# A change to a kernel

A Trainium2 kernel in Tile for eight cores. Each change is traced through the code before it is run; then its result is given, and at the end why.

## The inputs

From the reference program:

~~~python
D_MODEL = 1024
BATCH = 1
SEQ = 256
DEPTH = 2
GRID_W = 64
CTX_LEN = 256
EPS = 1e-6
ROPE_THETA = 10000.0
Q_BLOCK = 128
N_MOD = 6
CHUNK = 128
A_GROUPS = 4
A_WIDTH = 512
A_HEAD = A_WIDTH // A_GROUPS
B_WIDTH = 512
POOL_WINDOWS = (2, 4, 8, 16)
B_GROUP = B_WIDTH // len(POOL_WINDOWS)
AB_IN = 2 * A_WIDTH + B_WIDTH
AB_OUT = A_WIDTH + B_WIDTH
HEAD_DIM = 64
C_HEADS = 8
C_KV_HEADS = 2
C_Q = C_HEADS * HEAD_DIM
C_KV = C_KV_HEADS * HEAD_DIM
D_HEADS = 8
D_NOPE = 64
D_ROPE = 32
D_V = 64
Q_RANK = 384
KV_RANK = 256
OFF_KC = C_Q
OFF_VC = OFF_KC + C_KV
OFF_CQ = OFF_VC + C_KV
OFF_CKV = OFF_CQ + Q_RANK
OFF_KR = OFF_CKV + KV_RANK
CD_IN = OFF_KR + D_ROPE
CD_OUT = C_HEADS * HEAD_DIM + D_HEADS * D_V
D_FF = 2816
N_EXPERTS = 8
TOP_K = 2
D_FF_EXPERT = 2816
kernel_name = "hybrid_diffusion_prefix_trunk"
_drawn_inputs = setup_float32
def setup_float32(seed: int = 0) -> dict:
    key = jax.random.key(0)
    ks = iter(jax.random.split(key, 32))
    n_even = (DEPTH + 1) // 2
    n_odd = DEPTH // 2
    D = D_MODEL
    def nrm(shape, scale):
        return scale * jax.random.normal(next(ks), shape, jnp.float32)
    def gain(shape):
        return 1.0 + 0.1 * jax.random.normal(next(ks), shape, jnp.float32)
    return {
        "x": nrm((BATCH, SEQ, D), 1.0),
        "c": nrm((BATCH, D), 1.0),
        "ctx": nrm((BATCH, CTX_LEN, D), 1.0),
        "c_ctx": nrm((D,), 1.0),
        "ada_w": nrm((DEPTH, D, N_MOD * D), D ** -0.5),
        "ada_b": nrm((DEPTH, N_MOD * D), 0.02),
        "ab_w_in": nrm((n_even, D, AB_IN), D ** -0.5),
        "a_v_gain": gain((n_even, A_WIDTH)),
        "a_w_s": nrm((n_even, A_GROUPS, CHUNK, CHUNK), CHUNK ** -0.5),
        "a_b_s": gain((n_even, A_GROUPS, CHUNK)),
        "b_w_pool": nrm((n_even, len(POOL_WINDOWS), B_GROUP, B_GROUP), B_GROUP ** -0.5),
        "b_scale": gain((n_even, B_WIDTH)),
        "ab_w_out": nrm((n_even, AB_OUT, D), AB_OUT ** -0.5),
        "ffn_w_gate": nrm((n_even, D, D_FF), D ** -0.5),
        "ffn_w_up": nrm((n_even, D, D_FF), D ** -0.5),
        "ffn_w_down": nrm((n_even, D_FF, D), D_FF ** -0.5),
        "cd_w_in": nrm((n_odd, D, CD_IN), D ** -0.5),
        "c_q_gain": gain((n_odd, HEAD_DIM)),
        "c_k_gain": gain((n_odd, HEAD_DIM)),
        "d_cq_gain": gain((n_odd, Q_RANK)),
        "d_ckv_gain": gain((n_odd, KV_RANK)),
        "d_w_uq": nrm((n_odd, Q_RANK, D_HEADS * (D_NOPE + D_ROPE)), Q_RANK ** -0.5),
        "d_w_ukv": nrm((n_odd, KV_RANK, D_HEADS * (D_NOPE + D_V)), KV_RANK ** -0.5),
        "cd_w_out": nrm((n_odd, CD_OUT, D), CD_OUT ** -0.5),
        "moe_router": nrm((n_odd, D, N_EXPERTS), D ** -0.5),
        "moe_w_gate": nrm((n_odd, N_EXPERTS, D, D_FF_EXPERT), D ** -0.5),
        "moe_w_up": nrm((n_odd, N_EXPERTS, D, D_FF_EXPERT), D ** -0.5),
        "moe_w_down": nrm((n_odd, N_EXPERTS, D_FF_EXPERT, D), D_FF_EXPERT ** -0.5),
        "final_gain": gain((D,)),
    }
def setup_float32(seed=0):
    import zlib
    import numpy as np
    out = dict(_drawn_inputs(seed))
    spreads = {}
    factors = {'c_q_gain': 8.0, 'c_k_gain': 7.016, 'd_cq_gain': 3.794}
    for name, (base, spread) in spreads.items():
        noise = np.random.default_rng([zlib.crc32(name.encode()), seed]).standard_normal(out[name].shape)
        drawn = base * np.exp(spread * noise) if base else spread * noise
        out[name] = __import__('jax').numpy.asarray(drawn.astype(out[name].dtype))
    for name, factor in factors.items():
        out[name] = (out[name] * factor).astype(out[name].dtype)
    return out
def setup_inputs():
    return {k: jnp.asarray(v).astype(jnp.bfloat16) for k, v in setup_float32(0).items()}
~~~

## The kernel

This version passes the check below. Parts that the changes do not touch are left out, as marked.

~~~python
import numpy as np
import concourse.bass as bass
from concourse import mybir
BF = mybir.dt.bfloat16
F32 = mybir.dt.float32
H = mybir.dt.float16
I32 = mybir.dt.int32
ACT = mybir.ActivationFunctionType
OP = mybir.AluOpType
AX = mybir.AxisListType
G = [list(range(8))]
A8 = ("core_a", "core_b", "hbm")
EPS = 1e-6
NE = 8
FS = 352
MT = [(0, 128), (128, 128), (256, 96)]
MX = [0, 128, 224]
def input_shard_spec():
    return {
        "ada_w": (None, None, A8),
        "ada_b": (None, A8),
        "a_w_s": (None, None, ("core_b", "hbm"), None),
# ... lines 23 to 30 left out
def _pool_table():
    t = np.zeros((8, 96, 4, 64), np.float32)
    for r in range(8):
        s = min(max(32 * r - 8, 0), 208)
        for g, w in enumerate((2, 4, 8, 16)):
            for i in range(32):
                pos = 32 * r + i
# ... lines 38 to 42 left out
                for v in range(2):
                    t[r, 48 * v + pos - s, g, 32 * v + i] -= 1.0
    return t
def _rope(rot):
    ax = rot // 2
    t = np.arange(256)
    inv = 10000.0 ** (-np.arange(0, ax, 2, dtype=np.float32) / ax)
    ang = np.concatenate([(t // 64)[:, None] * inv, (t % 64)[:, None] * inv], -1).astype(np.float32)
    return np.cos(ang), np.sin(ang)
def _rope_table():
    out = np.zeros((8, 64, 192), np.float32)
    cc, sc = _rope(64)
    cd, sd = _rope(32)
    for r in range(8):
# ... lines 57 to 62 left out
        out[r, 32:, 128:160] = 1.0
    return out
def kernel(tc, ins, outs):
    nc = tc.nc
    V, S, T, P = nc.vector, nc.scalar, nc.tensor, nc.gpsimd
# ... lines 68 to 72 left out
    def sbpool(name, **kw):
        p = tc.sbuf_pool(name=name, bufs=1, **kw)
        es.append(p)
        return p.__enter__()
    wp = sbpool("wts")
    pers = sbpool("pers")
    cur = [pers]
    def phase(name):
        if cur[0] is not pers:
            es.pop().__exit__(None, None, None)
        cur[0] = sbpool(name, reuse_waits="tile") if name else pers
    psp = tc.psum_pool(name="ps", bufs=8)
    pp = psp.__enter__()
    def bank(dt=F32):
        return pp.tile([128, 512 if dt == F32 else 1024], dt, name="bank", tag="bank")
    PERS = set("cm zero iota1 iotaf eps dum xc s16a s16b vrow rtb gqk rtr ident triu onesD ones1 ct cth sil silf vec mine0 mine1 mt0 mt1 mods0 mods1 "
               "sc1_0 sc2_0 sc1_1 sc2_1 xT tmp sq hN rb h2 h1 rtf hb hm lg top nv0 ex".split())
    nrs = [0]
    def table(f, src=None):
        return S.activation(dum[:], eps[0:1, 0:1] if src is None else src, f, bias=eps[0:1, 0:1], scale=0.0)
    def rsq(dst, src, after=None):
        nrs[0] += 1
        t = at(list(dst.shape), F32, f"rsq{nrs[0]}")
        i = S.activation(t[:], src, ACT.Sqrt, bias=eps[0:dst.shape[0], 0:1])
        if after is not None:
            tc.add_manual_dep(i.ins, after.ins.name, NOSYNC, reason="table order")
        V.reciprocal(dst, t[:])
    def wt(shape, off, name, dt=BF):
        return wp.tile(shape, dt, name=name, tag=name, offset=off)
    def at(shape, dt, name, **kw):
        return (pers if name in PERS else cur[0]).tile(shape, dt, name=name, tag=name, **kw)
# ... lines 104 to 111 left out
    NOSYNC = mybir.DependencyInfo(mybir.DependencyClass.NoSync, mybir.DependencyReason.DATA)
    SYNC = mybir.DependencyInfo(mybir.DependencyClass.Sync, mybir.DependencyReason.DATA)
    gate = [None]
    depth = [2]
    def ldw(out, in_):
        i = ld(out=out, in_=in_)
        if gate[0] is not None:
            tc.add_manual_dep(i.ins, gate[0].ins.name, SYNC, reason="bulk load behind the exchange")
        if len(bulk) >= depth[0]:
            tc.add_manual_dep(i.ins, bulk[-depth[0]].ins.name, SYNC, reason="bulk load depth")
        bulk.append(i)
    def lds(out, in_):
        i = ld(out=out, in_=in_)
        tc.add_manual_dep(i.ins, bulk[-1].ins.name, NOSYNC, reason="small load behind the bulk load")
    xd, cd_ = ins["x"], ins["ctx"]
    vrow = at([96, 128], BF, "vrow")
    def lds2(out, in_):
        lds(out, in_)
    la = nc.scalar.dma_start
    GU = 11328
    DN = 6144
# ... lines 133 to 143 left out
    def kp(src):
        return src.rearrange("(k p) n -> p k n", p=128)
    ada = ins["ada_w"]
    cm = at([128, 256], H, "cm")
# ... lines 148 to 150 left out
    def rows(p):
        return nc.s_assert_within(32 * p - 8 + 8 * ((7 - p) // 7) - 8 * (p // 7), 0, 208), nc.s_assert_within(128 * (p // 4), 0, 128)
    def own(p):
        return nc.s_assert_within(8 - 8 * ((7 - p) // 7) + 8 * (p // 7), 0, 16)
    def vload(a, b, src, q=nc.sync.dma_start):
        q(out=vrow[a:b, :], in_=src.rearrange("(k p) -> k p", p=128))
# ... lines 157 to 165 left out
    for q, p, src, tt in chunks:
        q(out=tt[:], in_=src[0, bass.ds(rows(p)[1], 128), :])
    ldw(out=w_ada0[:, 4:8, :], in_=kp(ada[0, 512:1024, :]))
    for v, (q, p, src, tt) in enumerate(chunks):
        q(out=th[48 * v:48 * v + 48, :], in_=src[0, bass.ds(rows(p)[0], 48), :])
    win = ins["ab_w_in"]
    def ld_in(i):
        for h in range(2):
            ldw(out=w_in[i][:, 4 * h:4 * h + 4, :], in_=kp(win[0, 512 * h:512 * h + 512, 512 * i:512 * i + 512]))
    w_gu = [wt([128, 16 * FS], e * GU, f"w_gu{e}") for e in range(NE)]
    w_dn = [wt([128, 3, 1024], 8 * GU + e * DN, f"w_dn{e}") for e in range(NE)]
    def ld_down(dst, src):
        ldw(out=dst[:, 0:2, :], in_=src[0:256, :].rearrange("(m p) n -> p m n", p=128))
        ldw(out=dst[0:96, 2, :], in_=src[256:352, :])
    def ld_gu(es_, parts=(0, 1)):
        for e in es_:
            for a in parts:
                nm = ("moe_w_gate", "moe_w_up")[a]
                ldw(out=w_gu[e][:, 8 * FS * a:8 * FS * a + 8 * FS].rearrange("p (k n) -> p k n", k=8), in_=kp(ins[nm][0, e]))
    ld_in(1)
    idh = cm[:, 0:128]
    ident = at([128, 128], BF, "ident")
    V.tensor_copy(ident[:], cm[:, 0:128])
    triu = at([128, 128], BF, "triu")
    onesD = at([128, 128], BF, "onesD")
    V.memset(onesD[:], 1.0 / 1024)
    zero = at([128, 128], BF, "zero")
    V.memset(zero[:], 0.0)
    ones1 = at([128, 128], BF, "ones1")
    V.memset(ones1[:], 1.0)
    iota1 = at([128, 256], BF, "iota1")
    P.iota(iota1[:], [[1, 256]], base=1, channel_multiplier=0, allow_small_or_imprecise_dtypes=True)
    iotaf = at([128, 512], H, "iotaf")
    P.iota(iotaf[:], [[1, 512]], base=1, channel_multiplier=0, allow_small_or_imprecise_dtypes=True)
    vt_ps = bank(BF)
    T.transpose(vt_ps[:, 0:16], vrow[0:16, :], ident[0:16, 0:16])
# ... lines 202 to 217 left out
    V.tensor_copy(vec[:, 0:28], vr_ps[:, 0:28])
    vgain, bscale, fgain = vec[:, 32:36], vec[:, 36:40], vec[:, 40:48]
    def warm(n, after, bk_=None):
        ps = bank() if bk_ is None else bk_
        for i in range(n):
            m_ = T.matmul(ps[:], zero[:], iotaf[:], start=True, stop=True)
            tc.add_manual_dep(m_.ins, after.ins.name, SYNC, reason="clock keep-alive")
    mis = []
    def ada_mods(l, w):
        ps = bank()
        pv = ps[:, 0:24].rearrange("p (i v) -> p i v", v=4)
        T.matmul(ps[:, 0:24], zero[:], iotaf[:, 0:24], start=True, stop=False, skip_group_check=True)
        for k in range(8):
            for i in range(6):
                T.matmul(pv[:, i, :], w[:, k, 128 * i:128 * i + 128], sil[:, k, :], start=False, stop=(k == 7), skip_group_check=True)
        m = at([128, 6, 2], F32, f"mine{l}")
        t = at([128, 6, 2], F32, f"mt{l}")
        vb = vec[:, 16 + 6 * l:22 + 6 * l].unsqueeze(2).to_broadcast([128, 6, 2])
        V.tensor_add(t[:], pv[:, :, 2:4], vb)
        mi = V.tensor_add(m[:], pv[:, :, 0:2], t[:])
# ... lines 238 to 240 left out
        M = every[:].rearrange("p r (i v) -> p (r i) v", v=2)
# ... lines 242 to 244 left out
        V.tensor_scalar_add(sc2[:], M[:, 32:40, :], 1.0)
        return dict(sh1=M[:, 0:8, :], sc1=sc1, g1=M[:, 16:24, :], sh2=M[:, 24:32, :], sc2=sc2, g2=M[:, 40:48, :])
    def xchg(out, in_, src=None, **kw):
        with tc.collective(replica_groups=G, shared_outs=[out], sems=1) as cc:
            (recv,) = cc.sems
            inc = cc.remote_dma_broadcast_einops(out, in_, remote_sem=recv, **kw)
            gate[0] = src or cc.last_trigger
            cc.wait_inc(recv, inc, acquire=[out])
    def xchg2(outs_, ins_, src=None, **kw):
        with tc.collective(replica_groups=G, shared_outs=[o[:] for o in outs_], sems=2) as cc:
            incs = [cc.remote_dma_broadcast_einops(o[:], i, remote_sem=r, **kw) for o, i, r in zip(outs_, ins_, cc.sems)]
            gate[0] = src or cc.last_trigger
            for o, r, n in zip(outs_, cc.sems, incs):
                cc.wait_inc(r, n, acquire=[o[:]])
    def gather(out, in_, pat, src=None, **kw):
        xchg(out, in_, src, repeat=pat, **kw)
    def a2a(out, in_, src=None, pat="R p S f -> S p R f"):
        xchg(out, in_, src, rearrange=pat)
# ... lines 263 to 266 left out
    def msq(i):
        t, n = tiles[i]
        return S.activation(junk[0:n, :], t[0:n, :], ACT.Square, scale=1.0 / 32, accum_out=ms[0:n, i:i + 1])
    msq(0)
    msq(1)
# ... lines 272 to 294 left out
    def token_t(i):
# ... lines 296 to 298 left out
        tc.add_manual_dep(ti.ins, mis[0].ins.name, NOSYNC, reason="modulation vectors first")
        pst = bank(H)
        pv = pst[:].rearrange("p (k t) -> p k t", k=8)
        for k in range(8):
            T.transpose(pv[:, k, 0:n], tn[0:n, 128 * k:128 * k + 128], idh[0:n, 0:n])
        if i:
            S.copy(out=hCH[i][:], in_=pv[:, :, 0:n])
        else:
            V.tensor_copy(hCH[i][:], pv[:, :, 0:n])
    token_t(0)
# ... lines 309 to 321 left out
    def mod1(ap, k, v, eng):
        sc, sh = m0["sc1"][:, k, v:v + 1], m0["sh1"][:, k, v:v + 1]
        if eng == 2:
            P.tensor_scalar(ap, ap, sc, sh, OP.mult, OP.add)
        elif eng:
            S.activation(ap, ap, ACT.Identity, bias=sh, scale=sc)
        else:
            V.tensor_scalar(ap, ap, sc, sh, OP.mult, OP.add)
    for v in range(2):
# ... lines 331 to 346 left out
    for g in range(4):
        for k in range(8):
            T.matmul(pu[:, g, :], w_in[0][:, k, 128 * g:128 * g + 128], hH[:, k, :, bass.ds(oT_, 32)], start=(k == 0), stop=(k == 7), skip_group_check=True)
    ug = at([128, 4, 64], F32, "ug")
    ugi = S.activation(ug[:], pu, ACT.Gelu)
# ... lines 352 to 369 left out
    for g in range(4):
        T.matmul(ppv[:, g, :], zb[:, 128 * g:128 * g + 128], pt[:, g, :], start=True, stop=True, skip_group_check=True)
    pool_t = at([128, 4, 64], H, "pool_t")
    S.copy(out=pool_t[:], in_=ppv)
# ... lines 374 to 378 left out
    for g in range(4):
        for v in range(2):
            T.matmul(psv[:, g, v, :], vg[v][:, 128 * g:128 * g + 128], wsv[:, v, g, :], start=True, stop=True, skip_group_check=True)
    sb = at([128, 4, 2, 32], F32, "sb")
    for g in range(4):
        V.scalar_tensor_tensor(sb[:, g], psv[:, g], vgain[:, g:g + 1], bsb[:, g, :].unsqueeze(1).to_broadcast([128, 2, 32]), OP.mult, OP.add)
    V.tensor_mul(cat[:, 0:4, :], sb[:].rearrange("p g v t -> p g (v t)"), ug[:])
    psy = bank()
    pyv = psy[:, 0:256].rearrange("p (g t) -> p g t", g=4)
    for g in range(4):
        T.matmul(pyv[:, g, :], wpl[:, g, :], pool_t[:, g, :], start=True, stop=True, skip_group_check=True)
    V.tensor_mul(cat[:, 4:8, :], pyv, bscale.unsqueeze(2).to_broadcast([128, 4, 64]))
    tmp = at([128, 8, 64], F32, "tmp")
    def vb(a):
        return a.unsqueeze(3).to_broadcast([128, 8, 2, 32])
    def v4(a):
        return a.rearrange("p k (v t) -> p k v t", v=2)
    last = [None]
    sq = at([128, 8, 64], BF, "sq")
    hN = at([128, 8, 64], F32, "hN")
    xc = at([128, 8, 64], F32, "xc")
    rb = at([128, 64], F32, "rb")
    def resid(pss_, g, n=64, sc=None, st=None, np_=4, out=None, sh=None, wm=(0, 0)):
        st = bank() if st is None else st
        w = 8 // np_
        def bc(a, q):
            if n == 64:
                return a[:, q, :].unsqueeze(3).to_broadcast([128, q.stop - q.start, 2, 32])
            return a[:, q, 0:1].to_broadcast([128, q.stop - q.start, 32])
        def v4(a, q):
            return a[:, q, 0:n].rearrange("p k (v t) -> p k v t", v=2) if n == 64 else a[:, q, 0:n]
        for h in range(0, 8, w):
            q = slice(h, h + w)
            pv = pss_[h // 4][:, 0:4 * n].rearrange("p (k t) -> p k t", k=4)
            z = slice(h % 4, h % 4 + w)
            V.tensor_mul(v4(tmp, q), v4(pv, z), bc(g, q))
            last[0] = V.tensor_add(xT[:, q, 0:n], xT[:, q, 0:n], tmp[:, q, 0:n])
            si = S.activation(sq[:, q, 0:n], xT[:, q, 0:n], ACT.Square)
            for k in range(h, h + w):
                T.matmul(st[:, 0:n], onesD[:], sq[:, k, 0:n], start=(k == 0), stop=(k == 7))
            if wm[h // 4] and h % 4 == 4 - w:
                warm(wm[h // 4], si)
        V.tensor_mul(v4(xc, slice(0, 8)), v4(xT, slice(0, 8)), bc(sc, slice(0, 8)))
        rsq(rb[:, 0:n], st[:, 0:n])
        for h in (0, 4):
            q = slice(h, h + 4)
            last[0] = V.tensor_mul(hN[:, q, 0:n], xc[:, q, 0:n], rb[:, 0:n].unsqueeze(1).to_broadcast([128, 4, n]))
            if sh is not None:
                last[0] = V.tensor_add(v4(hN if out is None else out, q), v4(hN, q), bc(sh, q))
    pm2 = [bank(), bank()]
    for b_ in pm2:
        T.matmul(b_[:, 0:256], zero[:], iotaf[:, 0:256], start=True, stop=False, skip_group_check=True)
    for kh in (0, 4):
        for j in range(8):
            for k in range(kh, kh + 4):
                T.matmul(pm2[j // 4][:, 64 * (j % 4):64 * (j % 4) + 64], w_out[:, k, 128 * j:128 * j + 128], cat[:, k, :], start=False, stop=(k == 7), skip_group_check=True)
    h2 = at([128, 8, 64], H, "h2")
    resid(pm2, m0["g1"], 64, m0["sc2"], out=h2, sh=m0["sh2"], wm=(0, 9))
    table(ACT.Silu, rb[0:1, 0:1])
    warm(4, last[0])
    phase("ph_ffn")
    H2 = [at([128, 8, 256], H, f"H2{h}") for h in range(2)]
# ... lines 441 to 451 left out
    gqk = at([64, 4, 64], BF, "gqk")
    for i, nm in enumerate(("c_q_gain", "c_k_gain")):
        g = ins[nm][0:1, :].flatten().partition_broadcast(64)
        lds(gqk[:, 2 * i, :], g)
# ... lines 456 to 461 left out
    sg = at([128, 512], F32, "sg")
    for m, (o, n) in enumerate(MT):
        pg, pu_ = bank(), bank()
        for w, ps in ((w_fg, pg), (w_fu, pu_)):
# ... lines 466 to 469 left out
    table(ACT.Sqrt, fact[0:1, 2, 0:1])
    m1 = ada_mods(1, w_ada1)
    part = [at([128, 8, 4, 64], H, f"part{h}") for h in range(2)]
    fr = [at([128, 8, 256], H, f"fr{h}") for h in range(2)]
    psf = []
    for hf in range(2):
        for j in range(4 * hf, 4 * hf + 4):
            ps = bank()
            for m, (o, n) in enumerate(MT):
                T.matmul(ps[:], w_fd[0:n, m, 128 * j:128 * j + 128], fact[0:n, m, :], start=(m == 0), stop=(m == 2))
            src = ps[:].rearrange("p (s t) -> p s t", s=8)
            if j % 2:
                pi = S.copy(out=part[hf][:, :, j % 4, :], in_=src)
            else:
                V.tensor_copy(part[hf][:, :, j % 4, :], src)
    xchg2(fr, [p[:].rearrange("p s j t -> p s (j t)") for p in part], src=pi, rearrange="R p S f -> S p R f")
    co = ins["cd_w_out"][0]
    ldw(out=w_co[0:64, :, :], in_=co[0:512, :].rearrange("(r p) n -> p r n", p=64))
    ldw(out=w_co[64:128, :, :], in_=co[512:1024, :].rearrange("(r p) n -> p r n", p=64))
    ld_gu(range(0, 2))
    for hf in range(2):
        ps = bank()
        for r in range(8):
            T.matmul(ps[:, 0:256], idh, fr[hf][:, r, :], start=(r == 0), stop=(r == 7))
        psf.append(ps)
        if hf == 0:
            warm(3, pi)
    phase("ph_l1")
    tabs = at([64, 2, 10, 64], H, "tabs")
    for h0, hn, gi in ((0, 8, 0), (8, 2, 2)):
        for z in range(2):
            P.tensor_mul(tabs[:, z, h0:h0 + hn, :], rtb[:, 64 * z:64 * z + 64].unsqueeze(1).to_broadcast([64, hn, 64]),
                         gqk[:, gi + z, :].unsqueeze(1).to_broadcast([64, hn, 64]))
    vr3 = bank(BF)
    T.transpose(vr3[:, 0:13], vrow[64:77, :], ident[64:77, 64:77])
    V.tensor_copy(vec[:, 40:53], vr3[:, 0:13])
    h1 = at([128, 8, 64], H, "h1")
    resid(psf, m0["g2"], 64, m1["sc1"], np_=2, out=h1, sh=m1["sh1"], wm=(4, 6))
    rtf = at([128, 8, 8], F32, "rtf")
    ci = P.tensor_copy(rtf[:], rtr[:])
    tc.add_manual_dep(ci.ins, last[0].ins.name, NOSYNC, reason="late load")
    zp = []
    for a, b in ((1152, 1440), (768, 1152), (512, 768), (0, 512)):
        ps = bank()
        for k in range(8 if a else 4):
            T.matmul(ps[0:64, 0:b - a], h1[:, k, :], w_cd[:, k, a:b], start=(k == 0), stop=(k == 7))
        zp.append(ps)
# ... lines 517 to 532 left out
    def qk_norm(z, a, b):
        qi[0] = S.activation(sqz[:, a:b, :], z, ACT.Square, scale=0.125)
        V.tensor_reduce(st1[:, a:b], sqz[:, a:b], AX.X, OP.add)
        rsq(st1[:, a:b], st1[:, a:b])
        V.tensor_mul(zn[:, a:b], z, st1[:, a:b].unsqueeze(2).to_broadcast([64, b - a, 64]))
        V.tensor_mul(sqr[:, a:b, 0:32], zn[:, a:b, 32:64], tabs[:, 1, a:b, 0:32])
        V.tensor_mul(sqr[:, a:b, 32:64], zn[:, a:b, 0:32], tabs[:, 1, a:b, 32:64])
        V.tensor_mul(zn[:, a:b], zn[:, a:b], tabs[:, 0, a:b])
    qk_norm(zC[:, 0:128].rearrange("p (h d) -> p h d", d=64), 8, 10)
    P.tensor_add(pk[:, :, 64:128].rearrange("p (a b) d -> p a b d", a=2), zn[:, 8:10].unsqueeze(2).to_broadcast([64, 2, 4, 64]),
                 sqr[:, 8:10].unsqueeze(2).to_broadcast([64, 2, 4, 64]))
    pst = bank(H)
    pv = pst[:].rearrange("p (k t) -> p k t", k=16)
    for k in range(5):
        T.transpose(pv[:, k, :], cn[:, 128 * k:128 * k + 128], idh[0:64, 0:64])
    for k in range(4, 8):
        T.matmul(zD, h1[:, k, :], w_cd[:, k, 0:512], start=False, stop=(k == 7))
    cnT = at([128, 5, 64], H, "cnT")
    V.tensor_mul(cnT[:], pv[:, 0:5, :], vec[:, 48:53].unsqueeze(2).to_broadcast([128, 5, 64]))
    qd = []
    for a in range(2):
# ... lines 554 to 570 left out
    ci = S.copy(out=pk[:, :, 128:192].rearrange("p (a b) d -> p a b d", a=2),
           in_=zC[:, 128:256].rearrange("p (a d) -> p a d", a=2).unsqueeze(2).to_broadcast([64, 2, 4, 64]))
    tc.add_manual_dep(ci.ins, qi[0].ins.name, NOSYNC, reason="norms first")
    qr = at([64, 8, 2, 32], F32, "qr")
    qs = at([64, 8, 32], F32, "qs")
    def rt(a, b):
        return rtb[:, a:b].unsqueeze(1).to_broadcast([64, 8, b - a])
    for a in range(2):
        q4 = slice(4 * a, 4 * a + 4)
        S.copy(out=qs[:, q4], in_=qd[a][:, :, 64:96])
        S.copy(out=pk[:, q4, 192:256], in_=qd[a][:, :, 0:64])
    P.tensor_mul(qr[:, :, 0, 0:16], qs[:, :, 16:32], rt(160, 176))
    P.tensor_mul(qr[:, :, 0, 16:32], qs[:, :, 0:16], rt(176, 192))
    P.tensor_mul(qr[:, :, 1, :], qs[:], rt(128, 160))
    ri_ = V.tensor_add(pk[:, :, 256:288], qr[:, :, 0, :], qr[:, :, 1, :])
    tc.add_manual_dep(ri_.ins, ai.ins.name, NOSYNC, reason="last on the path")
    for a in range(2):
        q4 = slice(4 * a, 4 * a + 4)
        S.copy(out=pk[:, q4, 384:448], in_=kvp[a][:, :, 64:128])
        pi = S.copy(out=pk[:, q4, 288:352], in_=kvp[a][:, :, 0:64])
    rk = at([64, 8, 448], H, "rk")
    ti = table(ACT.Exp, pk[0:1, 7, 288:289])
    a2a(rk[:], pk[:], src=ri_)
    warm(8, pi)
    ld_gu([2, 3])
    ld_gu([4], [0])
    v2 = at([128, 4, 128], H, "v2")
    for i, vo in enumerate((128, 384)):
        for b in range(2):
            P.tensor_copy(v2[64 * b:64 * b + 64, :, 64 * i:64 * i + 64], rk[:].rearrange("p (c b) f -> p c b f", b=2)[:, :, b, vo:vo + 64])
    pq = bank(H)
    for r in range(8):
        T.transpose(pq[:, 64 * r:64 * r + 64], rk[:, r, 0:128], idh[0:64, 0:64])
    qT = [at([64, 256], H, "qT0"), at([96, 256], H, "qT1")]
    kT = [at([64, 512], H, "kT0"), at([96, 512], H, "kT1")]
    V.tensor_copy(qT[0][:].rearrange("p (r t) -> p r t", r=8), pq[0:64, 0:512].rearrange("p (r t) -> p r t", r=8)[:, :, 0:32])
    S.copy(out=kT[0][:], in_=pq[64:128, 0:512])
    pq, pk_ = bank(H), bank(H)
    for r in range(8):
        T.transpose(pq[0:96, 32 * r:32 * r + 32], rk[0:32, r, 192:288], idh[0:32, 0:32])
    for r in range(8):
        T.transpose(pk_[0:96, 64 * r:64 * r + 64], rk[:, r, 288:384], idh[0:64, 0:64])
    V.tensor_copy(qT[1][:], pq[0:96, 0:256])
    S.copy(out=kT[1][:], in_=pk_[0:96, 0:512])
    oT = at([128, 8, 32], H, "oT")
    mx = at([128, 4], F32, "mx")
    sm = at([128, 4], F32, "sm")
    pr = [at([128, 512], H, f"pr{c}") for c in range(4)]
    prT = [at([128, 4, 128], H, f"prT{c}") for c in range(4)]
    scs = []
    prev = [None]
    def score(c):
        i, b = c // 2, c % 2
        sc = (64, 96)[i] ** -0.5
        ps = bank()
        T.matmul(ps[:], qT[i][:, 128 * b:128 * b + 128], kT[i][:], start=True, stop=True)
        scs.append(ps)
        r_ = V.tensor_reduce(mx[:, c:c + 1], ps[:], AX.X, OP.max)
        if prev[0] is not None:
            tc.add_manual_dep(r_.ins, prev[0].ins.name, NOSYNC, reason="softmax order")
        m_ = prev[0] = V.tensor_scalar_mul(mx[:, c:c + 1], mx[:, c:c + 1], -sc)
        e_ = S.activation(pr[c][:], ps[:], ACT.Exp, bias=mx[:, c:c + 1], scale=sc, accum_out=sm[:, c:c + 1])
        return e_, m_
    e0, m1_ = score(0)
    e1, _ = score(1)
    score(2)
    score(3)
    pso = bank()
    for c in range(4):
        i, b = c // 2, c % 2
        V.reciprocal(sm[:, c:c + 1], sm[:, c:c + 1])
        V.tensor_scalar_mul(pr[c][:], pr[c][:], sm[:, c:c + 1])
        pt_ = bank(H)
        for r in range(4):
            T.transpose(pt_[:, 128 * r:128 * r + 128], pr[c][:, 128 * r:128 * r + 128], idh)
        if b:
            S.copy(out=prT[c][:].rearrange("p r q -> p (r q)"), in_=pt_[:, 0:512])
        else:
            V.tensor_copy(prT[c][:].rearrange("p r q -> p (r q)"), pt_[:, 0:512])
        for r in range(4):
            T.matmul(pso[64 * i:64 * i + 64, 128 * b:128 * b + 128], v2[:, r, 64 * i:64 * i + 64], prT[c][:, r, :], start=(r == 0), stop=(r == 3), skip_group_check=True)
        if b:
            oi = V.tensor_copy(oT[64 * i:64 * i + 64].rearrange("p r t -> p (r t)"), pso[64 * i:64 * i + 64, 0:256])
    ro = at([128, 8, 32], H, "ro")
    table(ACT.Sqrt, prT[3][0:1, 0, 0:1])
    a2a(ro[:], oT[:], src=oi)
    ld_gu([4], [1])
    ld_gu([5])
    pm2 = [bank(), bank()]
    for j in range(8):
        for r in range(8):
            T.matmul(pm2[j // 4][:, 32 * (j % 4):32 * (j % 4) + 32], w_co[:, r, 128 * j:128 * j + 128], ro[:, r, :], start=(r == 0), stop=(r == 7), skip_group_check=True)
    resid(pm2, m1["g1"], 32, m1["sc2"], sh=m1["sh2"])
    table(ACT.Exp, rb[0:1, 0:1])
    psl = bank()
    for k in range(8):
        T.matmul(psl[0:32, 0:8], hN[:, k, 0:32], rtf[:, k, :], start=(k == 0), stop=(k == 7))
    hb = at([128, 8, 32], H, "hb")
    S.copy(out=hb[:], in_=hN[:, :, 0:32])
    pst = bank(H)
    for k in range(8):
        T.transpose(pst[0:32, 128 * k:128 * k + 128], hb[:, k, :], idh)
    hm = at([32, 1032], H, "hm")
    S.copy(out=hm[:, 0:512], in_=pst[0:32, 0:512])
    S.copy(out=hm[:, 512:1024], in_=pst[0:32, 512:1024])
    lg = at([32, 8], F32, "lg")
    V.tensor_copy(lg[:], psl[0:32, 0:8])
    top = at([32, 8], F32, "top")
    V.max(top[:], lg[:])
    nv0 = at([32, 2], F32, "nv0")
    V.tensor_scalar_mul(nv0[:, 0:1], top[:, 0:1], -1.0)
    ex = at([32, 8], F32, "ex")
    S.activation(ex[:], lg[:], ACT.Exp, bias=nv0[:, 0:1])
    V.scalar_tensor_tensor(lg[:], lg[:], top[:, 1:2], ex[:], OP.is_ge, OP.mult)
    V.tensor_reduce(nv0[:, 1:2], lg[:], AX.X, OP.add)
    V.reciprocal(nv0[:, 1:2], nv0[:, 1:2])
    hi = V.tensor_scalar_mul(hm[:, 1024:1032], lg[:], nv0[:, 1:2])
    table(ACT.Silu, hm[0:1, 1024:1025])
    phase("ph_moe")
    hall = at([128, 2, 1032], H, "hall")
    gather(hall[:], hm[:], "R (p b) f -> S (R p) b f", sizes={"b": 2}, src=hi)
    depth[0] = 4
    def ld_dn(e):
        src = ins["moe_w_down"][0, e]
        ldw(out=w_dn[e][:, 0:2, :], in_=src[0:256, :].rearrange("(m p) n -> p m n", p=128))
        ldw(out=w_dn[e][:, 2, :], in_=src[224:352, :])
    for e in range(2):
        ld_dn(e)
    ld_gu([6])
    for e in range(2, 4):
        ld_dn(e)
    ld_gu([7])
    for e in range(4, 8):
        ld_dn(e)
    psp.__exit__(None, None, None)
    with tc.psum_pool(name="mps", bufs=1) as mp:
        bk = [mp.tile([128, 512], F32, name=f"bk{i}", tag=f"bk{i}") for i in range(8)]
        def half(i):
            return bk[i][:].rearrange("p (a n) -> p a n", a=2)
        sgm = [at([128, 256], F32, f"sgm{i}") for i in range(2)]
        for i in (2, 3):
            V.memset(bk[i][:], 0.0)
            P.memset(sgm[i - 2][:], 0.0)
        for i in (4, 5, 6, 7):
            T.matmul(bk[i][:], zero[:], iotaf[:], start=True, stop=True)
        mk = at([128, 2, 8], BF, "mk")
        V.tensor_scalar(mk[:], hall[:, :, 1024:1032], 0.0, None, OP.is_gt)
        rkp = bk[0][:, 0:24].rearrange("p (a e) -> p a e", a=3)
        T.matmul(rkp[:, 2, :], ones1[:], mk[:, 0, :], start=True, stop=False, skip_group_check=True)
        T.matmul(rkp[:, 2, :], ones1[:], mk[:, 1, :], start=False, stop=True, skip_group_check=True)
        T.matmul(rkp[:, 0, :], triu[:], mk[:, 0, :], start=True, stop=True, skip_group_check=True)
        T.matmul(rkp[:, 1, :], ones1[:], mk[:, 0, :], start=True, stop=False, skip_group_check=True)
        T.matmul(rkp[:, 1, :], triu[:], mk[:, 1, :], start=False, stop=True, skip_group_check=True)
        ri = at([1, 16], I32, "ri")
        V.tensor_scalar(ri[:, 0:8], rkp[0:1, 2, :], 1.0, 256.0, OP.max, OP.min)
        r1 = at([128, 2, 8], F32, "r1")
        V.scalar_tensor_tensor(r1[:], rkp[:, 0:2, :], 1.0, mk[:], OP.add, OP.mult)
        cnt = at([128, 8], F32, "cnt")
        cnti = V.tensor_copy(cnt[:], rkp[:, 2, :])
        smt = at([128, 4, 256], H, "smt")
        yc = [at([128, 2, 768], H, f"yc{i}") for i in range(4)]
        sub = tc.sbuf_pool(name="sub1", bufs=1, reuse_waits="tile")
        cur[0] = sub.__enter__()
        pe_t = [at([128, 2, 256], BF, f"pe{e}") for e in range(4)]
        mul = [None]
        yc0 = [None]
        def onehot(e):
            for b in range(2):
                i = V.tensor_scalar(pe_t[e % 4][:, b, :], iota1[:], r1[:, b, e:e + 1], None, OP.is_equal)
                if mul[0] is not None:
                    tc.add_manual_dep(i.ins, mul[0].ins.name, NOSYNC, reason="after the product")
        onehot(0)
        gt = at([128, 2, 8], F32, "gt")
        mkf = at([128, 2, 8], F32, "mkf")
        cum = at([128, 9], F32, "cum")
        V.memset(cum[:, 0:1], 0.0)
        one8 = at([128, 8], F32, "one8")
        V.memset(one8[:], 1.0)
        V.tensor_tensor_scan(cum[:, 1:9], one8[:], cnt[:], 0.0, OP.mult, OP.add)
        V.tensor_scalar_min(ri[:, 8:16], cum[0:1, 0:8], 512.0)
        onehot(1)
        why = "the counts are clamped to 1..256 and the starts to 0..512 just before the load"
        def vals(eng, a, b, hi):
            return nc.values_load_multi_w_load_instructions(ri[0:1, a:b], engines=[eng], min_val=1 if a == 0 else 0, max_val=hi,
                                                            skip_runtime_bounds_check_because=why)[1]
        ET = mybir.EngineType
        regs = {}
        for nm, eng, et in (("pe", T, ET.PE), ("act", S, ET.Activation), ("dve", V, ET.DVE)):
            ns = vals(et, 0, 8, 256)
            for h in (0, 4):
                pat = [[(1, v)] if nm == "pe" else [(1, v), (256, 2)] for v in ns[h:h + 4]]
                for z in range(0, 4, 4 if nm == "pe" else 2):
                    w = 4 if nm == "pe" else 2
                    eng.move_shape([eng.shape_register(h + z + q) for q in range(w)], pat[z:z + w])
            regs[nm] = [eng.shape_register(q) for q in range(8)]
            if nm == "act":
                for h in (0, 4):
                    eng.move_shape([eng.shape_register(8 + h + q) for q in range(4)], [[(1, v)] for v in ns[h:h + 4]])
                regs["act1"] = [eng.shape_register(8 + q) for q in range(8)]
        ost = vals(ET.DVE, 8, 16, 512) + vals(ET.Activation, 8, 16, 512)
        hg = [at([128, 8, 256], BF, f"hg{i}") for i in range(2)]
        fa = at([128, NE, 3, 256], BF, "fa")
        def gather_mm(e, j):
            pb = half(j % 2)
            for a in range(2):
                k = 2 * j + a
                for b in range(2):
                    T.matmul(pb[:, a, :].shape_from_register(regs["pe"][e]), hall[:, b, 128 * k:128 * k + 128],
                             pe_t[e % 4][:, b, :].shape_from_register(regs["pe"][e]), start=(b == 0), stop=(b == 1), skip_group_check=True)
            dst = hg[e % 2][:, 2 * j:2 * j + 2, :]
            if j < 3:
                S.activation(dst.shape_from_register(regs["act"][e]), pb.shape_from_register(regs["act"][e]), ACT.Copy)
            else:
                mul[0] = V.tensor_scalar(dst.shape_from_register(regs["dve"][e]), pb.shape_from_register(regs["dve"][e]), 1.0, None, OP.mult)
        def gu_mm(e, m):
            o = MX[m]
            pb = half(4 + m)
            for a in range(2):
                for k in range(8):
                    T.matmul(pb[:, a, :].shape_from_register(regs["pe"][e]), w_gu[e][:, (8 * a + k) * FS + o:(8 * a + k) * FS + o + 128],
                             hg[e % 2][:, k, :].shape_from_register(regs["pe"][e]), start=(k == 0), stop=(k == 7), skip_group_check=True)
            s_ = sgm[m % 2]
            S.activation(s_[:].shape_from_register(regs["act1"][e]), pb[:, 0, :].shape_from_register(regs["act1"][e]), ACT.Silu)
            mul[0] = V.tensor_mul(fa[:, e, m, :], s_[:], pb[:, 1, :])
            if m == 1 and yc0[0] is not None:
                tc.add_manual_dep(mul[0].ins, yc0[0].ins.name, NOSYNC, reason="bank first")
            if m == 2:
                V.memset(fa[0:32, e, 2, :], 0.0)
        nd = [0]
        def down_mm(e, i):
            pb = half((2, 3, 7)[nd[0] % 3])
            nd[0] += 1
            for a in range(2):
                j = 2 * i + a
                for m in range(3):
                    T.matmul(pb[:, a, :].shape_from_register(regs["pe"][e]), w_dn[e][:, m, 128 * j:128 * j + 128],
                             fa[:, e, m, :].shape_from_register(regs["pe"][e]), start=(m == 0), stop=(m == 2), skip_group_check=True)
            dst = yc[i][:, :, bass.ds(ost[8 * (i > 0) + e], 256)]
            if i:
                S.copy(out=dst, in_=pb)
            else:
                yc0[0] = V.tensor_copy(dst, pb)
        cp = at([128, 2, 8], F32, "cp")
        chi = at([128, 2, 4], F32, "chi")
        scm = at([128, 2, 512], H, "scm")
        scl = at([128, 512], H, "scl")
        for j in range(4):
            gather_mm(0, j)
        P.tensor_copy(gt[:], hall[:, :, 1024:1032])
        P.tensor_copy(mkf[:], mk[:])
        P.tensor_tensor(cp[:], r1[:], cum[:, 0:8].unsqueeze(1).to_broadcast([128, 2, 8]), OP.add)
        P.tensor_mul(cp[:], cp[:], mkf[:])
        def scatter_matrix(e):
            def after(i):
                tc.add_manual_dep(i.ins, mul[0].ins.name, NOSYNC, reason="after the product")
            if e == 1:
                after(V.tensor_reduce(chi[:, :, 0:1], cp[:], AX.X, OP.max))
                after(V.tensor_reduce(chi[:, :, 1:2], cp[:], AX.X, OP.add))
                after(V.tensor_reduce(chi[:, :, 3:4], gt[:], AX.X, OP.add))
                P.tensor_sub(chi[:, :, 1:2], chi[:, :, 1:2], chi[:, :, 0:1])
                after(V.tensor_tensor(cp[:], cp[:], chi[:, :, 0:1].to_broadcast([128, 2, 8]), OP.is_equal))
                P.tensor_mul(cp[:], cp[:], gt[:])
            if e == 2:
                after(V.tensor_reduce(chi[:, :, 2:3], cp[:], AX.X, OP.add))
                P.tensor_sub(chi[:, :, 3:4], chi[:, :, 3:4], chi[:, :, 2:3])
            b = (e - 2) % 2
            if e in (2, 3):
                P.tensor_scalar(scm[:, b, :], iotaf[:], chi[:, b, 0:1], chi[:, b, 2:3], OP.is_equal, OP.mult)
            if e in (4, 5):
                P.tensor_scalar(scl[:], iotaf[:], chi[:, b, 1:2], chi[:, b, 3:4], OP.is_equal, OP.mult)
                P.tensor_add(scm[:, b, :], scm[:, b, :], scl[:])
        for e in range(NE):
            more = e + 1 < NE
            gu_mm(e, 2)
            if e == NE - 1:
                b7 = bk[0][:].bitcast(H).rearrange("p (s t) -> p s t", s=4)
                for s in range(4):
                    for b in range(2):
                        T.transpose(b7[:, s, 128 * b:128 * b + 128], scm[:, b, 128 * s:128 * s + 128], idh)
                S.copy(out=smt[:, 0:2], in_=b7[:, 0:2])
                V.tensor_copy(smt[:, 2:4], b7[:, 2:4])
            if e >= 1:
                scatter_matrix(e)
            if more:
                gather_mm(e + 1, 0)
                gather_mm(e + 1, 1)
            gu_mm(e, 0)
            if e:
                down_mm(e - 1, 0)
                down_mm(e - 1, 1)
            gu_mm(e, 1)
            if more:
                gather_mm(e + 1, 2)
                gather_mm(e + 1, 3)
            if e + 2 < NE:
                onehot(e + 2)
            if e:
                down_mm(e - 1, 2)
                down_mm(e - 1, 3)
        ys = [wt([128, 4, 512], 2 * GU + 4096 * h, f"ys{h}", H) for h in range(2)]
        part2 = [wt([128, 8, 4, 32], 2 * GU + 8192 + 2048 * h, f"part2{h}", H) for h in range(2)]
        yr = [wt([128, 8, 128], 4 * GU + 2048 * h, f"yr{h}", H) for h in range(2)]
        def slots(hf, s, bi):
            pb = bk[bi][:].bitcast(H)[:, 512 * (s % 2):512 * (s % 2) + 512]
            for j in range(4):
                T.transpose(pb[:, 128 * j:128 * j + 128], yc[2 * hf + j // 2][:, j % 2, 128 * s:128 * s + 128], idh)
            if s % 2:
                S.copy(out=ys[hf][:, s, :], in_=pb)
            else:
                V.tensor_copy(ys[hf][:, s, :], pb)
        def scat(hf, j):
            return bk[(4, 5, 6, 1)[j]][:, 256 * hf:256 * hf + 256]
        def scatter(hf, ss):
            for j in range(4):
                for s in ss:
                    T.matmul(scat(hf, j), ys[hf][:, s, 128 * j:128 * j + 128], smt[:, s, :], start=False, stop=(s == 3), skip_group_check=True)
        for hf in range(2):
            slots(hf, 0, 0)
            slots(hf, 1, 0)
        for i in range(4):
            down_mm(NE - 1, i)
        for j in range(4):
            T.matmul(bk[(4, 5, 6, 1)[j]][:], zero[:], iotaf[:], start=True, stop=False, skip_group_check=True)
        for hf in range(2):
            scatter(hf, (0, 1))
        for hf in range(2):
            slots(hf, 2, (2, 7)[hf])
            slots(hf, 3, (2, 7)[hf])
            scatter(hf, (2, 3))
            for j in range(4):
                src = scat(hf, j).rearrange("p (b s t) -> p s t b", b=2, s=8)
                dst = part2[hf][:, :, j, :].rearrange("p s (t b) -> p s t b", b=2)
                if j % 2:
                    S.copy(out=dst, in_=src)
                else:
                    pi = V.tensor_copy(dst, src)
        xchg2(yr, [p[:].rearrange("p s j t -> p s (j t)") for p in part2], rearrange="R p S f -> S p R f")
        warm(5, pi, bk[3])
        for hf in range(2):
            for r in range(8):
                T.matmul(bk[(0, 2)[hf]][:, 0:128], idh, yr[hf][:, r, :], start=(r == 0), stop=(r == 7))
        table(ACT.Sqrt, part2[1][0:1, 0, 3, 0:1])
        resid([bk[0], bk[2]], m1["g2"], 32, fgain.unsqueeze(2), bk[7], np_=2)
        hmo = [at([32, 512], BF, f"hmo{h}") for h in range(2)]
        oall = [wt([32, 8, 512], 8192 * h, f"oall{h}") for h in range(2)]
        for hf in range(2):
            pb = bk[3 + hf][:]
            S.copy(out=hb[:, 4 * hf:4 * hf + 4, :], in_=hN[:, 4 * hf:4 * hf + 4, 0:32])
            pb = pb.bitcast(H)
            for k in range(4):
                T.transpose(pb[0:32, 128 * k:128 * k + 128], hb[:, 4 * hf + k, :], idh)
            if hf:
                V.tensor_copy(hmo[hf][:], pb[0:32, 0:512])
            else:
                S.copy(out=hmo[hf][:], in_=pb[0:32, 0:512])
        xchg2(oall, [h[:] for h in hmo], repeat="R p f -> S p R f")
        for hf, q in enumerate((nc.sync, nc.scalar)):
            q.dma_start(out=outs[0][0, :, 512 * hf:512 * hf + 512].rearrange("(r p) f -> p r f", r=8), in_=oall[hf][:])
        sub.__exit__(None, None, None)
    for p in reversed(es):
        p.__exit__(None, None, None)
~~~

## The check

Each version is built for the chip and then run in the instruction-level simulator with its race detector on. The run must end, and the outputs must be finite and agree with the reference within bounds. A version can fail by a data race, a semaphore race, a deadlock, NaN or inf, wrong values, a read of memory that it has not written, or a refusal by the build. The simulator fills memory that was never written with NaN and refuses most reads of bytes that still belong to an earlier tile. Tile gives a tile its slot at its first write; tiles of one tag take their slots in the order in which the code first writes them, while other ready work may be reordered; a deadlock over slots is found when the kernel is built. The race detector takes semaphore waits and drains, with what follows from them, as order. Queue order serves between TensorE's matmuls and transposes, except in the row-tile case below; on another engine it does not order a compute instruction's write after an earlier compute instruction's read, whatever the distance. It also counts as data races, when nothing orders them, two engines on one PSUM bank and 32-partition quadrant, reads included; two matmuls from different row tiles of one tiling mode into one bank and quadrant; and two Pool instructions in which different Q7 cores both read or both write the same 16 partitions, the cores being counted from each operand's start partition. A wait on an engine's compute instruction covers its earlier compute instructions. Most reads of SBUF or PSUM bytes last written under another tensor's name are refused, padding included.

## Change 1, to the kernel above

~~~diff
--- before.py
+++ after.py
@@ -708,10 +708,11 @@
         def half(i):
             return bk[i][:].rearrange("p (a n) -> p a n", a=2)
         sgm = [at([128, 256], F32, f"sgm{i}") for i in range(2)]
-        for i in (2, 3):
+        for i in range(2):
+            P.memset(sgm[i][:], 0.0)
+        for i in range(3):
             V.memset(bk[i][:], 0.0)
-            P.memset(sgm[i - 2][:], 0.0)
-        for i in (4, 5, 6, 7):
+        for i in range(3, 8):
             T.matmul(bk[i][:], zero[:], iotaf[:], start=True, stop=True)
         mk = at([128, 2, 8], BF, "mk")
         V.tensor_scalar(mk[:], hall[:, :, 1024:1032], 0.0, None, OP.is_gt)
@@ -797,8 +798,8 @@
             if m == 2:
                 V.memset(fa[0:32, e, 2, :], 0.0)
         nd = [0]
-        def down_mm(e, i):
-            pb = half((2, 3, 7)[nd[0] % 3])
+        def down_mm(e, i, bi=None):
+            pb = half((2, 3, 7)[nd[0] % 3] if bi is None else bi)
             nd[0] += 1
             for a in range(2):
                 j = 2 * i + a
@@ -879,38 +880,48 @@
             else:
                 V.tensor_copy(ys[hf][:, s, :], pb)
         def scat(hf, j):
-            return bk[(4, 5, 6, 1)[j]][:, 256 * hf:256 * hf + 256]
+            return bk[((4, 5), (2, 3))[hf][j // 2]][:, 256 * (j % 2):256 * (j % 2) + 256]
         def scatter(hf, ss):
             for j in range(4):
                 for s in ss:
                     T.matmul(scat(hf, j), ys[hf][:, s, 128 * j:128 * j + 128], smt[:, s, :], start=False, stop=(s == 3), skip_group_check=True)
-        for hf in range(2):
-            slots(hf, 0, 0)
-            slots(hf, 1, 0)
-        for i in range(4):
-            down_mm(NE - 1, i)
-        for j in range(4):
-            T.matmul(bk[(4, 5, 6, 1)[j]][:], zero[:], iotaf[:], start=True, stop=False, skip_group_check=True)
-        for hf in range(2):
-            scatter(hf, (0, 1))
-        for hf in range(2):
-            slots(hf, 2, (2, 7)[hf])
-            slots(hf, 3, (2, 7)[hf])
-            scatter(hf, (2, 3))
+        def clear(hf):
+            for bi in ((4, 5), (2, 3))[hf]:
+                T.matmul(bk[bi][:], zero[:], iotaf[:], start=True, stop=False, skip_group_check=True)
+        def pack(hf):
             for j in range(4):
                 src = scat(hf, j).rearrange("p (b s t) -> p s t b", b=2, s=8)
                 dst = part2[hf][:, :, j, :].rearrange("p s (t b) -> p s t b", b=2)
                 if j % 2:
                     S.copy(out=dst, in_=src)
                 else:
-                    pi = V.tensor_copy(dst, src)
+                    i = V.tensor_copy(dst, src)
+            return i
+        slots(0, 0, 3)
+        slots(0, 1, 3)
+        for i, bi in enumerate((1, 6, 0, 7)):
+            down_mm(NE - 1, i, bi)
+        clear(0)
+        scatter(0, (0, 1))
+        slots(0, 2, 1)
+        slots(0, 3, 1)
+        slots(1, 0, 6)
+        slots(1, 1, 6)
+        scatter(0, (2, 3))
+        pack(0)
+        clear(1)
+        scatter(1, (0, 1))
+        slots(1, 2, 0)
+        slots(1, 3, 0)
+        scatter(1, (2, 3))
+        pi = pack(1)
         xchg2(yr, [p[:].rearrange("p s j t -> p s (j t)") for p in part2], rearrange="R p S f -> S p R f")
-        warm(5, pi, bk[3])
+        warm(4, pi, bk[7])
         for hf in range(2):
             for r in range(8):
-                T.matmul(bk[(0, 2)[hf]][:, 0:128], idh, yr[hf][:, r, :], start=(r == 0), stop=(r == 7))
+                T.matmul(bk[(1, 6)[hf]][:, 0:128], idh, yr[hf][:, r, :], start=(r == 0), stop=(r == 7))
         table(ACT.Sqrt, part2[1][0:1, 0, 3, 0:1])
-        resid([bk[0], bk[2]], m1["g2"], 32, fgain.unsqueeze(2), bk[7], np_=2)
+        resid([bk[1], bk[6]], m1["g2"], 32, fgain.unsqueeze(2), bk[0], np_=2)
         hmo = [at([32, 512], BF, f"hmo{h}") for h in range(2)]
         oall = [wt([32, 8, 512], 8192 * h, f"oall{h}") for h in range(2)]
         for hf in range(2):
~~~

### Trace

1. The hunks, in order.
   - Init: both `sgm` tiles are cleared first by Pool. Banks 0, 1, 2 get `V.memset` (before: 2, 3). Banks 3 to 7 get the zero matmul (before: 4 to 7).
   - `down_mm` gains `bi`, and the last expert passes it. `nd` still counts.
   - `scat` moves from banks (4,5,6,1), split by `hf`, to banks (4,5) for `hf` 0 and (2,3) for `hf` 1, split by `j % 2`.
   - `clear` and `pack` are new functions. The tail is reordered, with `slots` in banks 3, 1, 6, 0 and `down_mm(7, i)` in banks 1, 6, 0, 7.
   - After the exchange: `warm(4, pi, bk[7])`, the reduction in banks 1 and 6, and `resid` statistics in bank 0.

2. Init: are all bytes read later written? `rkp` lives in `bk[0][:, 0:24]`. Its matmuls follow the memset in program order on another engine, and Tile's access history makes T wait for V. `rkp[:, 2, :]` opens with `start=True`. By the Trainium skill's PSUM page, that clears the bank's written bits and overwrites. Region 0 is one matmul with `start=True`. Region 1 opens with start and then accumulates, with nothing between its two matmuls. The memset neither sets nor clears bits, so the values are unchanged. V may write fp32 to PSUM, and P touches only `sgm`, in SBUF. Both `sgm` tiles are still cleared over all 256 columns before Silu writes the counted part. The two Pool memsets go to different tiles. This closes.

3. Main loop, `bi=None`. The test is `if bi is None`, so a later `bi` of 0 is not mistaken for absent. Trip e=1 calls `down_mm(0, 0..3)` with `nd` 0..3: banks 2, 3, 7, 2. The last trip e=7 calls `down_mm(6, ·)` with `nd` 24..27: banks 2, 3, 7, 2. The copy reads all 512 columns while the matmuls write only n per half. Banks 2 (memset), 3 and 7 (zero matmul) are fully written beforehand. This closes.

4. Last expert: banks 1, 6, 0, 7 for i = 0, 1, 2, 3. The full `pb` is read again, so each bank must be wholly written and finite.
   - Bank 1: memset, then gather results in the counted columns, last from `gather_mm(7, 3)`, which V reads.
   - Bank 6: zero matmul, then `gu_mm(7, 2)`.
   - Bank 7: zero matmul, then earlier down results.
   - Bank 0: `b7` writes `s` 0..3 times 256 fp16, which is 1024 fp16 or the whole 2 KiB, in aligned pairs.

   Could fp16 pairs read as fp32 be NaN? The scatter matrix holds gates of magnitude at most about 1. The high half is then at most 0x3C00 apart from sign, so the fp32 exponent is well below all ones. The value is finite and small, and so is its fp16 copy.

5. Do those leftover columns reach a result? `yc` gets 256 columns from `ost`. The counts sum to 512 (two experts per token, 256 tokens), so start7 + count7 = 512 and the leftovers land in columns 512 and up, inside 768. With count7 = 0 the start is 512 and the whole write lies above. `slots` reads up to column 511. The surplus of earlier experts is overwritten by the next expert in order. The leftovers are never read.

6. `slots(0, 0, 3)` and `slots(0, 1, 3)` come before the last down product. They read `yc` columns 0..255. Expert 7 has at most 256 rows, so it starts at 256 or later, and these columns are final after expert 6. `slots(1, 0, 6)` and `slots(1, 1, 6)` now come after expert 7's copies, which is also right. Bank 3's earlier reader is S copying `down_mm(6, 1)` (`nd` 25). Tile makes the transposes wait for it.

7. Bank sharing inside `slots`: s=0 takes fp16 0..511 and V reads it, s=1 takes 512..1023 and S reads it. A transpose clears only bits, and nothing accumulates there. V, S and T meet on one bank. Tile serializes any same-bank pair of two engines within a tensor, read against read included.

8. `clear(0)`: zero matmuls over 512 columns in banks 4 and 5 with `start=True`, after V's and S's last reads of `gu_mm(7, 0)` and `gu_mm(7, 1)`. All bits are now set and the data is 0. `scatter(0, (0, 1))`: j=0 bank 4 columns 0..255, j=1 bank 4 columns 256..511, j=2 and j=3 likewise in bank 5. Every matmul has `start=False`, so the two interleaved groups of a bank never clear each other. Does any `start=True` or transpose hit banks 4 or 5 before `pack(0)`? The instructions between are `slots` in banks 1 and 6 and scatter matmuls. None does.

9. `slots(0, 2, 1)` and `slots(0, 3, 1)` reuse bank 1 after V's copy of `down_mm(7, 0)`. They read `yc[0]` and `yc[1]`, which `down_mm(7, 0)` and `down_mm(7, 1)` completed. `slots(1, 0, 6)` waits for S's copy out of bank 6. `scatter(0, (2, 3))` then has `ys[0][:, 2]` and `ys[0][:, 3]` and completes four terms per output. `smt` was written for all four `s` at e=7.

10. `pack(0)`: the layout of `src` is 256 = 2·8·16 and of `dst` 8·32, as before. Now j=0 (V) and j=1 (S) read one bank, 4, and j=2, j=3 read bank 5. Is that a bank conflict? It would be if unordered, since the skill's PSUM page counts read against read. Both views are of the same tile `bk[4]`, so the bank tracker adds the wait. The cost is time only.

11. `clear(1)`: banks 2 and 3. Bank 2 was last read for `down_mm(6, 3)` and bank 3 by the first two `slots`. All precede it in program order and are tracked. `scatter(1, (0, 1))`, then `slots(1, 2, 0)` and `slots(1, 3, 0)` in bank 0 after S copied `down_mm(7, 2)`. They do not touch banks 2 or 3. `scatter(1, (2, 3))` finishes, and `pack(1)` returns the V copy of j=2, so `pi` is bound. All four `part2[1]` slices and all of `part2[0]` are written before `xchg2`, whose input tiles are tracked.

12. SBUF overlays: `ys`, `part2`, `yr` keep offsets and shapes. `ys[1]` is now first written after `down_mm(7, ·)`, and `part2[0]` before `ys[1][:, 2]`. They occupy disjoint ranges (8192 bytes of `ys`, then 2048 each). The experts' weights beneath were last read in trips 2, 3 and 4, so no wait runs backwards.

13. After the exchange: `warm` writes all of `bk[7]`, last read by S for `down_mm(7, 3)`, and nobody reads it afterwards. `bk[1]` and `bk[6]` columns 0..127 are written with `start=(r == 0)`. `resid` reads `4*n` = 128 columns of exactly those two. Statistics go to `bk[0]`, distinct from both, after `slots(1, 3, 0)` was read. The final transposes use `bk[3]` and `bk[4]`, whose `pack` readers come earlier. All matmuls here use 128 rows, so no row-tile pair arises.

14. Weighing: no fault was found. The riskiest new access is the full read of bank 0 for `down_mm(7, 2)`, over fp16 remnants. It is closed by `b7` filling the bank with finite data and by `ost` placing leftovers at column 512 or above. Next is the shared-bank read in `pack`, closed by Tile's same-bank ordering. The forecast is a pass.

Verdict before the run: it passes the check (chance of passing: 91 in 100).

### Result

The version passed the check.

## Why change 1 passed

A near version read memory that it had not written, or went out of bounds:

~~~text
concourse.bass_interp.WorkerFailure: Worker process crashed during simulation: 1 (exit code 1), 2 (exit code 1), 3 (exit code 1), 4 (exit code 1), 5 (exit code 1), 6 (exit code 1), 7 (exit code 1), 8 (exit code 1)
Worker 1 raised RuntimeError: Attempt to read data for psum tensor bk1_1517 (id: 72) accessed memory that's potentially conflicting with
- bank_1286 (line 87, id: 60)
(The other workers' errors are in this exception's `raised`, and on stderr.)
~~~

From that version to this one:

~~~diff
--- before.py
+++ after.py
@@ -709,8 +709,9 @@
             return bk[i][:].rearrange("p (a n) -> p a n", a=2)
         sgm = [at([128, 256], F32, f"sgm{i}") for i in range(2)]
-        for i in (2, 3):
+        for i in range(2):
+            P.memset(sgm[i][:], 0.0)
+        for i in range(3):
             V.memset(bk[i][:], 0.0)
-            P.memset(sgm[i - 2][:], 0.0)
-        for i in (4, 5, 6, 7):
+        for i in range(3, 8):
             T.matmul(bk[i][:], zero[:], iotaf[:], start=True, stop=True)
         mk = at([128, 2, 8], BF, "mk")
~~~

The place that could break most easily is bank 1. `down_mm(NE - 1, 0, 1)` ends in `yc0[0] = V.tensor_copy(dst, pb)`, which reads all 512 columns of `bk[1]`. The gather and down matmuls before it write only the counted columns of each 256-column half, through `shape_from_register(regs["pe"][e])`.

This version covers the rest with `for i in range(3): V.memset(bk[i][:], 0.0)`. The near version initialised only banks 2 and 3 by memset and 4 to 7 by matmul. Its uncounted columns of `bk1` therefore still belonged to an earlier `bank` tile, which is what the message reports: psum tensor `bk1_1517` against `bank_1286`. The message names no instruction; that copy is likely the reader.

The deciding rule comes from the stated check and the message: most reads of SBUF or PSUM bytes last written under another tensor's name are refused.

The kernel before the change did not initialise bank 1 either. There its gather reads were register-shaped, and the full-width `T.matmul(bk[(4, 5, 6, 1)[j]][:], zero[:], iotaf[:], ...)` came before the full-width scatter reads. Bank 6 had its zero matmul in both versions. Bank 0 is filled by the eight `b7` transposes before its full read, so its new memset is probably spare (not run).

On a chip. No chip run of this version is shown, and a pass in the simulator leaves that open.

The trace in hindsight. The forecast was right. Step 4 decided it: it requires every bank read through the full `pb` to be wholly written, and closes bank 1 with "memset, then gather results in the counted columns". The near version's failure is exactly that line's absence.

Recounted: `nd` 24..27 gives banks 2, 3, 7, 2, and the remnants of expert 7 start at column 512 or above. Step 14 ranks bank 0 as riskiest, but `b7` fills that bank anyway, while bank 1 has only the memset. The pass settles the doubts of steps 10 and 12 for the simulator only. The trace named no fault, and no step rested on left-out lines.

To carry over. When a result read at full width is moved to another PSUM bank whose matmuls are register-shaped, check that a full-width write under that bank's own tile name comes before the read.
